# A change to a kernel

A Trainium2 kernel in raw Bass. Each change is traced through the code before it is run; then its result is given, and at the end why.

## The inputs

From the reference program:

~~~python
D_MODEL = 2048
BATCH = 1
SEQ = 256
DEPTH = 1
CHUNK = 64
D_HGRN = D_MODEL // 2
HGRN_HEAD_DIM = 128
HGRN_HEADS = D_HGRN // HGRN_HEAD_DIM
D_POOL = D_MODEL - D_HGRN
POOL_WINDOWS = (2, 4, 8, 16)
N_POOL_GROUPS = len(POOL_WINDOWS)
POOL_GROUP_DIM = D_POOL // N_POOL_GROUPS
D_IN = 4 * D_HGRN + D_POOL
D_FF = 5632
RMS_EPS = 1e-6
kernel_name = "hymba_style_hgrn2_pool_macaron_block"
_drawn_inputs = setup_inputs
def setup_inputs(seed: int = 0) -> dict:
    key = jax.random.key(seed)
    ks = jax.random.split(key, 20)
    n = jax.random.normal
    def gain(k, d):
        return 1.0 + 0.02 * n(k, (DEPTH, d), jnp.float32)
    return {
        "x": n(ks[0], (BATCH, SEQ, D_MODEL), jnp.float32),
        "ffn1_pre_g": gain(ks[1], D_MODEL),
        "ffn1_w_gate": n(ks[2], (DEPTH, D_MODEL, D_FF), jnp.float32) * D_MODEL ** -0.5,
        "ffn1_w_up": n(ks[3], (DEPTH, D_MODEL, D_FF), jnp.float32) * D_MODEL ** -0.5,
        "ffn1_w_down": n(ks[4], (DEPTH, D_FF, D_MODEL), jnp.float32) * D_FF ** -0.5,
        "ffn1_post_g": gain(ks[5], D_MODEL),
        "mix_pre_g": gain(ks[6], D_MODEL),
        "w_in": n(ks[7], (DEPTH, D_MODEL, D_IN), jnp.float32) * D_MODEL ** -0.5,
        "hgrn_lb_logits": n(ks[8], (DEPTH + 1, D_HGRN), jnp.float32),
        "hgrn_g_norm": gain(ks[9], HGRN_HEAD_DIM),
        "w_pool": n(ks[10], (DEPTH, N_POOL_GROUPS, POOL_GROUP_DIM, POOL_GROUP_DIM), jnp.float32) * POOL_GROUP_DIM ** -0.5,
        "pool_scale": gain(ks[11], D_POOL),
        "w_out": n(ks[12], (DEPTH, D_MODEL, D_MODEL), jnp.float32) * D_MODEL ** -0.5,
        "mix_post_g": gain(ks[13], D_MODEL),
        "ffn2_pre_g": gain(ks[14], D_MODEL),
        "ffn2_w_gate": n(ks[15], (DEPTH, D_MODEL, D_FF), jnp.float32) * D_MODEL ** -0.5,
        "ffn2_w_up": n(ks[16], (DEPTH, D_MODEL, D_FF), jnp.float32) * D_MODEL ** -0.5,
        "ffn2_w_down": n(ks[17], (DEPTH, D_FF, D_MODEL), jnp.float32) * D_FF ** -0.5,
        "ffn2_post_g": gain(ks[18], D_MODEL),
    }
def setup_inputs(seed=0):
    import zlib
    import numpy as np
    out = dict(_drawn_inputs(seed))
    spreads = {}
    factors = {'ffn1_pre_g': 3.28,
     'ffn1_post_g': 4.731,
     'hgrn_g_norm': 24.148,
     'pool_scale': 18.369,
     'mix_post_g': 10.977,
     'ffn2_pre_g': 18.521,
     'ffn2_post_g': 35.168}
    for name, (base, spread) in spreads.items():
        noise = np.random.default_rng([zlib.crc32(name.encode()), seed]).standard_normal(out[name].shape)
        drawn = base * np.exp(spread * noise) if base else spread * noise
        out[name] = __import__('jax').numpy.asarray(drawn.astype(out[name].dtype))
    for name, factor in factors.items():
        out[name] = (out[name] * factor).astype(out[name].dtype)
    return out
~~~

## The kernel

This version passes the check below. Parts that the changes do not touch are left out, as marked.

~~~python
import concourse.bass as bass
from concourse import mybir
from concourse.alu_op_type import AluOpType as ALU
from contextlib import ExitStack
P = 128
SEQ, D, FF = 256, 2048, 5632
TOK = SEQ // P
KC = D // P
FC = FF // P
NT = 512
FTILES = FF // NT
DN = D // NT
DH = D // 2
HEADS = DH // P
INTILES = 5 * DH // NT
# ... lines 16 to 19 left out
RING = 8
AHEAD = 5
SPLIT = 4
UNITS = {1: ((0, 0), (0, 1), (1, 0), (1, 1), (0, 2), (1, 2), (0, 3), (1, 3)),
         2: ((0, 0), (1, 0), (0, 1), (1, 1), (0, 2), (1, 2), (0, 3), (1, 3))}
# ... lines 25 to 47 stand in the diff
    LOADS.append(len(_same) + 1)
    FREED.append(_same[-1] + 1 if _same else 0)
def area(q):
    return (q + 1) % 2
T2, T4, T3, T1, B22, B11, B21 = range(7)
# ... lines 53 to 57 left out
def build(nc, x_d, g1pre_d, w1g_d, w1u_d, w1d_d, g1post_d, mixpre_d, win_d, lb_d, gnorm_d,
          wpool_d, psc_d, wout_d, mixpost_d, g2pre_d, w2g_d, w2u_d, w2d_d, g2post_d, out_d):
# ... lines 60 to 66 left out
    def at(name, kib, shape, dt=f32):
        return nc.alloc_sbuf_tensor_at(name, shape, dt, offset=base + int(kib * K))
    raw = at("raw", 0, [P, RING, 1024])
    wlo = at("wlo", 0, [P, RING, 1024], f32r)
    whi = at("whi", 32, [P, RING, 1024], f32r)
    hT = at("hT", 64, [P, FC, SEQ])
    hT_lo = at("hT_lo", 64, [P, FC, SEQ], f32r)
    hT_hi = at("hT_hi", 108, [P, FC, SEQ], f32r)
    sraw = [at("srawA", 16, [P, 7, NT]), at("srawB", 108, [P, 7, NT])]
    slo = [at("sloA", 16, [P, 7, NT], f32r), at("sloB", 108, [P, 7, NT], f32r)]
    shi = [at("shiA", 48, [P, 7, NT], f32r), at("shiB", 122, [P, 7, NT], f32r)]
    xf = at("xf", 90, [P, NS, 2, SEQ])
    Sf = at("Sf", 96, [P, 4, NS, P])
    S_hi = at("S_hi", 136, [P, 4, NS, P], f32r)
    S_lo = at("S_lo", 142, [P, 4, NS, P], f32r)
# ... lines 82 to 87 stand in the diff
    vrow = at("vrow", 204.5, [P, P])
    vcol = at("vcol", 205, [P, VROWS])
    ss = at("ss", 205.5, [P, 6, TOK, DN])
    ms = at("ms", 205.75, [P, 6, TOK])
    rr = at("rr", 205.875, [P, 6, TOK])
    mhalf = at("mhalf", 206, [P, TOK * HEADS])
    lbt = at("lbt", 206.125, [P, 6, HEADS])
    hss = at("hss", 206.375, [P, TOK, HEADS])
    hms = at("hms", 206.5, [P, TOK, HEADS])
# ... lines 97 to 103 stand in the diff
    yT_lo = hT_lo
    vrest = at("vrest", 64, [P, P])
    T = at("T", 64, [P, HEADS, SEQ])
    pooledT = at("pooledT", 64, [P, HEADS, SEQ])
# ... lines 108 to 119 left out
    with ExitStack() as ctx:
        ps = [ctx.enter_context(nc.psum_tensor(f"ps{i}", [P, NT], f32)) for i in range(8)]
        def sem(name):
            return ctx.enter_context(nc.semaphore(name))
        raw_in = [sem(f"raw_in{i}") for i in range(RING)]
        s_in = [sem("s_in_a"), sem("s_in_b")]
# ... lines 126 to 131 stand in the diff
        x_in = [sem(f"x_in{i}") for i in range(len(XCOLS))]
        vec_in, vrest_in, gain_in, mixw_in = sem("vec_in"), sem("vrest_in"), sem("gain_in"), sem("mixw_in")
        ident_ok, consts_ok = sem("ident_ok"), sem("consts_ok")
        vcol_tr, vcol_ok = sem("vcol_tr"), sem("vcol_ok")
        silu_ok, h_ok = sem("silu_ok"), sem("h_ok")
        h_tr, h_hi, h_lo = sem("h_tr"), sem("h_hi"), sem("h_lo")
        y_done, y_free, y_sq = sem("y_done"), sem("y_free"), sem("y_sq")
        ms_ok, r_ok = sem("ms_ok"), sem("r_ok")
        xn_ok, x_sq = sem("xn_ok"), sem("x_sq")
        x_tr, x_hi, x_lo = sem("x_tr"), sem("x_hi"), sem("x_lo")
        u_tr, u_hi, u_lo = sem("u_tr"), sem("u_hi"), sem("u_lo")
        dv, gp = sem("dv"), sem("gp")
        nat_ok, in_tr, in_ev, fk_ok = sem("nat_ok"), sem("in_tr"), sem("in_ev"), sem("fk_ok")
        lb_in, lb_exp = sem("lb_in"), sem("lb_exp")
        lev_ready, lev_done, s_last = sem("lev_ready"), sem("lev_done"), sem("s_last")
        o_done, o_sq, hms_ok, hr_ok, orn_ok = (sem(n) for n in ("o_done", "o_sq", "hms_ok", "hr_ok", "orn_ok"))
        pool_mm, pool_ev, wp_mm, yp_hi, yp_lo = (sem(n) for n in ("pool_mm", "pool_ev", "wp_mm", "yp_hi", "yp_lo"))
        yrec_ok, yr_tr, yr_hi, yr_lo = (sem(n) for n in ("yrec_ok", "yr_tr", "yr_hi", "yr_lo"))
        out_ok = sem("out_ok")
# ... lines 151 to 154 left out
        out_kc = list(range(KC // 2, KC)) + list(range(KC // 2))
        def flat(ap):
            return ap.rearrange("p a b -> p (a b)")
        @block.sync
        def _(sp):
            def load(g, src):
                if FREED[g]:
                    sp.wait_ge(w_used, FREED[g])
                dst = raw[:, slot(g), :]
                if src.shape[1] == 2:
                    dst = dst.rearrange("p (c f) -> p c f", c=2)
                sp.dma_start(dst, src).then_inc(raw_in[slot(g)], 16)
            def up(b, w):
                f = 0 if b == U1 else 1
                rows = [m[0].rearrange("(c p) f -> p c f", p=P) for m in w]
# ... lines 170 to 174 left out
                def sums(j, s):
                    q = NS * (j - 1) + s
                    a = area(q)
                    if q >= 2:
                        sp.wait_ge(p_done, 7 * (NQ * f + q - 1))
                    elif q == 1:
                        sp.wait_ge(w_used, b + 12)
                    sp.dma_start(sraw[a][:, T1:T1 + 2, :], part(1, PAIRS[s], j)).then_inc(s_in[a], 16)
                    sp.dma_start(sraw[a][:, B11:B11 + 2, :], part(0, PAIRS[s], j)).then_inc(s_in[a], 16)
                for h in range(16):
# ... lines 185 to 187 left out
                    if h == 11:
                        sums(1, 0)
                sums(1, 1)
                plain(1, 0)
                plain(1, 1)
                for j in range(1, FTILES):
                    plain(j, 2)
                    sums(j, 2)
                    plain(j, 3)
                    if j < FTILES - 1:
                        sums(j + 1, 0)
                    plain(j, 4)
                    if j < FTILES - 1:
# ... lines 201 to 215 stand in the diff
                sp.dma_start(x[:, :, cols], xv[:, :, cols]).then_inc(x_in[n], 16)
# ... lines 217 to 230 stand in the diff
                sp.wait_ge(xn_ok, TOK * DN * 2 + DN * t + n + w)
                sp.dma_start(ov[:, t, n * NT:(n + w) * NT], x[:, t, n * NT:(n + w) * NT]).then_inc(out_ok, 16)
            sp.wait_ge(out_ok, 16 * len(stores))
        @block.gpsimd
        def _(pool):
            count = [0]
            def link(ins):
                count[0] += 1
                ins.then_inc(gp, 1)
                pool.wait_ge(gp, count[0])
            link(nc.gpsimd.memset(ident[:], 0.0))
# ... lines 242 to 247 left out
            def load_gain(b, gain):
                pool.wait_ge(w_used, b)
                pool.dma_start(gpost[:], gain[0:1, :].broadcast_to([P, D])).then_inc(gain_in, 16)
            def token_sums(f):
# ... lines 252 to 257 left out
                a11, a12, a21, a22 = (xf[:, :, c, t * P:(t + 1) * P] for t in range(TOK) for c in range(2))
# ... lines 259 to 261 left out
                nc.gpsimd.tensor_tensor(Sf[:, 3], a12, Sf[:, 1], ALU.subtract).then_inc(sf_ok, 1)
# ... lines 263 to 267 left out
            pool.wait_ge(w_used, IN)
            pool.dma_start(gn_sb[:], gnorm_d[0:1, :].broadcast_to([P, P])).then_inc(mixw_in, 16)
# ... lines 270 to 305 left out
        def _(act):
            def hi(g):
                if g >= END:
                    return
                act.wait_ge(raw_in[slot(g)], 16 * LOADS[g])
                nc.scalar.activation(whi[:, slot(g), :], raw[:, slot(g), :], ACT.Copy).then_inc(hi_ready, 1)
# ... lines 312 to 314 left out
            def block_hi(f, j, s):
                q = NS * (j - 1) + s
                a = area(q)
                act.wait_ge(s_in[a], 32 * (NQ // 2 * f + q // 2 + 1))
                nc.scalar.activation(flat(shi[a][:, B22:B21 + 1, :]), flat(sraw[a][:, B22:B21 + 1, :]),
                                     ACT.Copy).then_inc(s_hi, 1)
            def sum_hi(f, j, s):
                q = NS * (j - 1) + s
                a = area(q)
                act.wait_ge(s_t, NQ * f + q + 1)
                nc.scalar.activation(flat(shi[a][:, T2:T1 + 1, :]), flat(sraw[a][:, T2:T1 + 1, :]),
                                     ACT.Copy).then_inc(s_hi, 1)
            squares = {x_sq: 0, y_sq: 0}
            before = []
            def square(dst, src, signal):
                if before:
                    act.wait_ge(*before[-1])
# ... lines 332 to 348 left out
            def unit_hi(step, g0, u):
# ... lines 350 to 352 left out
                for c in range(4):
                    k = 4 * n + c
                    ins = nc.scalar.activation(xT_hi[:, k, t * P:(t + 1) * P], ps[TB[u % 3]][:, c * P:(c + 1) * P],
                                               ACT.Copy, scale=vcol[:, g0 + k:g0 + k + 1])
                ins.then_inc(u_hi, 1)
            def hidden_out(f, j):
                for c in range(2):
                    act.wait_ge(h_tr, 2 * (FTILES * f + j) + 1 + c)
                    nc.scalar.activation(flat(hT[:, 4 * j + 2 * c:4 * j + 2 * c + 2, :]), ps[4 + c][:],
# ... lines 362 to 371 stand in the diff
                if j == 0:
                    act.wait_ge(r_ok, 7 if f else 1)
                for t in range(TOK):
                    nc.scalar.activation(nat[:, t, :], ps[t][:], ACT.Silu,
                                         scale=rr[:, k, t:t + 1]).then_inc(silu_ok, 1)
            def first_tile(b):
                f = 0 if b == U1 else 1
                for h in range(9 if f else 0, 16):
                    hi(b + h)
# ... lines 381 to 392 left out
                    if h == (9 if f else 14):
                        act.wait_ge(sf_ok, f + 1)
                        nc.scalar.activation(S_hi[:].rearrange("p a b c -> p (a b c)"),
                                             Sf[:].rearrange("p a b c -> p (a b c)"), ACT.Copy).then_inc(sfhi_ok, 1)
# ... lines 397 to 404 left out
            def up_tile(b, j):
# ... lines 406 to 417 left out
                act.wait_ge(p_done, 7 * (NQ * f + NS * j - 1) + 1)
                act.wait_ge(post_ok, 8 * pp)
                nc.scalar.activation(U[0][:], ps[4][:], ACT.Copy).then_inc(p1_ok, 1)
# ... lines 421 to 444 left out
            def pair_middle(k, d, b):
                act.wait_ge(y_done, 4 * d + 1)
                y_square(k, 0, 0, 0)
                y_square(k, 0, 1, 0)
                act.wait_ge(w_used, b)
                y_square(k, 0, 0, 1)
                y_square(k, 0, 1, 1)
                hi(b + AHEAD - 1)
            def pair_last(k, d, b, between):
                hi(b + 1)
                for t in range(TOK):
                    for n in range(2):
                        if t and n:
                            act.wait_ge(w_used, b)
# ... lines 459 to 490 left out
            def to_ffn2(k, b, g0):
# ... lines 492 to 499 left out
                hi(b + 4)
                unit_hi(2, g0, 2)
                hi(b + 5)
                unit_hi(2, g0, 3)
                hi(b + 6)
# ... lines 505 to 507 left out
                hi(b + 7)
                unit_square(k + 1, 2, 2)
                unit_square(k + 1, 2, 3)
                unit_hi(2, g0, 5)
                hi(b + 8)
# ... lines 513 to 528 stand in the diff
            act.wait_ge(ident_ok, 1)
            nc.scalar.activation(nat[:, 0, 0:1], ident[:, 0:1], ACT.Copy)
            act.wait_ge(vcol_ok, 1)
            x_hi_part(0, G_FFN1, 0)
            up(U1)
            down(D1, 0, 1)
            to_mixer(1, IN, G_MIX)
            for p in range(SPLIT, 8 * INTILES):
# ... lines 537 to 540 left out
                if 1 <= t <= 4 and h == 4:
                    act.wait_ge(in_tr, t)
                    dst, fn = (T, ACT.Sigmoid) if t <= 2 else (qP, ACT.Copy)
                    h0 = 4 * ((t - 1) % 2)
# ... lines 545 to 547 left out
                if p == 65:
                    act.wait_ge(lev_done, len(LEVELS) + 2)
                    for c in range(2):
                        nc.scalar.activation(S[:, 4 * c:4 * c + 4, 2 * P:3 * P],
                                             ps[6 + c][:].rearrange("p (h t) -> p h t", h=4),
                                             ACT.Copy).then_inc(s_last, 1)
# ... lines 554 to 558 left out
                if p == 73:
                    act.wait_ge(pool_mm, 1)
                    for c in range(2):
                        nc.scalar.activation(flat(pooledT[:, 2 * c:2 * c + 2, :]), ps[4 + c][:],
                                             ACT.Copy).then_inc(pool_ev, 1)
# ... lines 564 to 571 left out
                if h == 7:
                    act.wait_ge(w_used, IN + 8 * t + 8)
# ... lines 574 to 583 left out
            for i in range(2):
                for h in range(KC):
                    if i == 0 and h in (0, 4):
                        act.wait_ge(yr_tr, h // 4 + 1)
                        for c in range(2):
                            nc.scalar.activation(flat(yT_hi[:, h + 2 * c:h + 2 * c + 2, :]), ps[4 + h // 2 + c][:],
                                                 ACT.Copy).then_inc(yr_hi, 1)
# ... lines 591 to 599 left out
        def _(dve):
            count = [0]
            V = nc.vector
            def link(ins):
                count[0] += 1
                ins.then_inc(dv, 1)
                dve.wait_ge(dv, count[0])
            def lo(g):
                if g >= END:
                    return
                dve.wait_ge(hi_ready, g + 1)
                V.tensor_tensor(wlo[:, slot(g), :], raw[:, slot(g), :],
                                whi[:, slot(g), :].bitcast(f32), ALU.subtract).then_inc(lo_ready, 1)
# ... lines 613 to 615 left out
            def block_sums(f, j, s):
# ... lines 617 to 619 left out
                dve.wait_ge(s_in[a], 32 * (NQ // 2 * f + q // 2 + 1))
# ... lines 621 to 623 left out
                V.tensor_tensor(w[:, T4, :], w[:, B21, :], w[:, T2, :], ALU.subtract).then_inc(s_t, 1)
                dve.wait_ge(s_t, NQ * f + q + 1)
                dve.wait_ge(s_hi, 2 * (NQ * f + q) + 1)
                V.tensor_tensor(flat(slo[a][:, B22:B21 + 1, :]), flat(w[:, B22:B21 + 1, :]),
                                flat(shi[a][:, B22:B21 + 1, :]).bitcast(f32), ALU.subtract).then_inc(s_lo, 1)
            def sum_lo(f, j, s):
                q = NS * (j - 1) + s
                a = area(q)
                dve.wait_ge(s_hi, 2 * (NQ * f + q) + 2)
                V.tensor_tensor(flat(slo[a][:, T2:T1 + 1, :]), flat(sraw[a][:, T2:T1 + 1, :]),
                                flat(shi[a][:, T2:T1 + 1, :]).bitcast(f32), ALU.subtract).then_inc(s_lo, 1)
            def token_sums_lo(f):
                dve.wait_ge(sfhi_ok, f + 1)
                V.tensor_tensor(S_lo[:].rearrange("p a b c -> p (a b c)"), Sf[:].rearrange("p a b c -> p (a b c)"),
                                S_hi[:].rearrange("p a b c -> p (a b c)").bitcast(f32),
                                ALU.subtract).then_inc(sprep_ok, 1)
# ... lines 640 to 647 left out
            def unit_lo(step, g0, u):
                t, n = UNITS[step][u]
                dve.wait_ge(u_hi, 8 * (step - 1) + u + 1)
                for c in range(4):
                    k = 4 * n + c
                    ins = V.scalar_tensor_tensor(out=xT_lo[:, k, t * P:(t + 1) * P], in0=ps[TB[u % 3]][:, c * P:(c + 1) * P],
                                                 scalar=vcol[:, g0 + k:g0 + k + 1],
                                                 in1=xT_hi[:, k, t * P:(t + 1) * P].bitcast(f32),
                                                 op0=ALU.mult, op1=ALU.subtract)
                    if c % 2:
                        ins.then_inc(u_lo, 1)
            def mean_square(k, signal, n, t0=0, t1=TOK, over=1.0):
                dve.wait_ge(signal, n)
                link(V.tensor_reduce(out=ms[:, k, t0:t1], in_=ss[:, k, t0:t1, :], op=ALU.add, axis=AX.X))
# ... lines 662 to 670 stand in the diff
                for t in range(TOK):
                    dve.wait_ge(silu_ok, 2 * (FTILES * f + j) + t + 1)
                    V.scalar_tensor_tensor(out=nat[:, t, :], in0=ps[2 + t][:], scalar=rr[:, k, t:t + 1],
                                           in1=nat[:, t, :], op0=ALU.mult, op1=ALU.mult).then_inc(h_ok, 1)
            def combine(f, j):
                pp = (FTILES - 1) * f + j - 1
                def add(out, a, b, products, after=None):
                    dve.wait_ge(p_done, 7 * (NQ * f + NS * j - 1) + products)
                    if after is not None:
                        dve.wait_ge(post_ok, 8 * pp + after)
                    V.tensor_tensor(out[:], a[:], b[:], ALU.add).then_inc(post_ok, 1)
                dve.wait_ge(p1_ok, pp + 1)
                add(U[1], ps[6], U[0], 2)
# ... lines 684 to 747 left out
            def pair_middle(d, b):
                for n in range(2):
                    for t in range(TOK):
                        dve.wait_ge(y_sq, 8 * d + 2 * n + t + 1)
                        y_gain(d, 0, t, n)
                lo(b + AHEAD - 1)
# ... lines 754 to 799 left out
            def to_ffn2(k, b, g0):
# ... lines 801 to 833 left out
                lo(b + 8)
            def tail(d, k):
                last_gain(d, 0, 0)
                for t in range(TOK):
# ... lines 838 to 840 left out
                    dve.wait_ge(r_ok, 3 * d + 2 + t)
                    for n in range(DN):
                        residual(d, k, t, n)
# ... lines 844 to 857 stand in the diff
            x_lo_part(0, G_FFN1, 0)
            up(U1)
            down(D1, 0)
            to_mixer(1, IN, G_MIX)
            def level_pairs(tensor, m):
                return flat(tensor[:]).rearrange("p (g two m) -> p g two m", two=2, m=m)
            def take_level(li):
                m = LEVELS[li]
                dve.wait_ge(lev_done, li + 2)
                for c in range(2):
                    for q in range(4):
                        h = 4 * c + q
                        dst = S[:, h, 0:SEQ].rearrange("p (g two m) -> p g two m", two=2, m=m)[:, :, 1, :]
# ... lines 871 to 883 left out
            for p in range(SPLIT, 8 * INTILES):
                t, h = p // 8, p % 8
                if p == 7:
# ... lines 887 to 889 left out
                    V.tensor_tensor(l1, vcol[:, LB1:LB1 + 8], tmp, ALU.subtract).then_inc(lb_in, 1)
# ... lines 891 to 898 left out
                if t in (1, 2) and h == 5:
                    dve.wait_ge(in_ev, 2 * t)
                    h0 = 4 * (t - 1)
# ... lines 902 to 905 left out
                    V.tensor_scalar(flat(kR[:, h0:h0 + 4, :]), flat(T[:, h0:h0 + 4, :]), -1.0, 1.0,
                                    ALU.mult, ALU.add).then_inc(fk_ok, 1)
# ... lines 908 to 927 left out
                if p == 70:
                    dve.wait_ge(hr_ok, 1)
                    for c in range(4):
                        b, h0 = c // 2, 4 * (c % 2)
# ... lines 932 to 940 left out
                if p == 73:
                    dve.wait_ge(pool_mm, 1)
                    for c in range(2, 4):
                        V.tensor_copy(flat(pooledT[:, 2 * c:2 * c + 2, :]), ps[4 + c][:]).then_inc(pool_ev, 1)
                if p == 75:
                    dve.wait_ge(nat_ok, 18)
                    for b in range(TOK):
                        V.tensor_tensor(orn[:, b, 0:NT], orn[:, b, 0:NT], sg[:, b, 0:NT], ALU.mult).then_inc(yrec_ok, 1)
# ... lines 949 to 960 left out
            for b in range(TOK):
                V.tensor_tensor(orn[:, b, NT:DH], orn[:, b, NT:DH], sg[:, b, NT:DH], ALU.mult).then_inc(yrec_ok, 1)
            for i in range(2):
                for h in range(KC):
                    if i == 0 and h in (0, 4):
                        for c in range(2):
                            dve.wait_ge(yr_hi, h // 2 + c + 1)
                            V.tensor_tensor(flat(yT_lo[:, h + 2 * c:h + 2 * c + 2, :]), ps[4 + h // 2 + c][:],
                                            flat(yT_hi[:, h + 2 * c:h + 2 * c + 2, :]).bitcast(f32),
                                            ALU.subtract).then_inc(yr_lo, 1)
# ... lines 971 to 980 left out
        def _(pe):
            mm = nc.tensor.matmul
            def three(bank, a_hi, a_lo, s, c0, start, stop, skip=False):
                mm(bank, a_hi, whi[:, s, c0:c0 + NT], start=start, stop=False, skip_group_check=skip)
                mm(bank, a_hi, wlo[:, s, c0:c0 + NT], start=False, stop=False, skip_group_check=skip)
                return mm(bank, a_lo, whi[:, s, c0:c0 + NT], start=False, stop=stop, skip_group_check=skip)
            def narrow_half(g, n, banks):
                pe.wait_ge(lo_ready, g + 1)
                for c in range(2):
                    k = 2 * n + c
                    for t in range(TOK):
# ... lines 992 to 1000 stand in the diff
                    for h in range(2):
# ... lines 1002 to 1017 stand in the diff
                pe.wait_ge(lo_ready, b + last + 1)
# ... lines 1019 to 1025 stand in the diff
                        ins.then_inc(y_done, 1)
            def wide_split(b, order, a_hi, a_lo, between=None):
                last = len(order) - 1
                for t in range(TOK):
                    for n in range(2):
                        for h in range(last - SPLIT + 1, last + 1):
                            if between and t and n and h == last - SPLIT + 2:
# ... lines 1033 to 1039 stand in the diff
                            ins.then_inc(y_done, 1)
            def transpose_unit(step, u):
                t, n = UNITS[step][u]
                pe.wait_ge(xn_ok, 8 * (step - 1) + u + 1)
# ... lines 1044 to 1049 left out
            def first_halves():
                transpose_unit(1, 1)
                for t in range(TOK):
                    pe.wait_ge(y_free, 5 + 2 * t)
                    for h in range(SPLIT):
# ... lines 1055 to 1057 left out
                        if t == 0:
                            pe.wait_ge(lo_ready, IN + h + 1)
# ... lines 1060 to 1063 left out
                        if t:
                            ins.then_inc(w_used, 1)
# ... lines 1066 to 1071 left out
            def both_first_halves(b):
                for t in range(TOK):
                    for h in range(SPLIT):
# ... lines 1075 to 1087 left out
                        if t:
                            ins.then_inc(w_used, 1)
# ... lines 1090 to 1141 left out
            def product(n, q, start):
                a = area(q)
                k0 = 2 * PAIRS[q % NS]
                one, two = slice(0, P), slice(P, 2 * P)
                bank, col, k, rows = {1: (4, B11, k0, one), 2: (0, B21, k0 + 1, one), 3: (2, B22, 3, None),
                                      4: (1, T4, k0 + 1, two), 5: (5, T1, 0, None), 6: (6, T2, 1, None),
                                      7: (7, T3, 2, None)}[n]
                if rows is None:
                    l_hi, l_lo = S_hi[:, k, q % NS, :], S_lo[:, k, q % NS, :]
                else:
                    l_hi, l_lo = xT_hi[:, k, rows], xT_lo[:, k, rows]
                mm(ps[bank][:], l_hi, shi[a][:, col, :], start=start, stop=False, skip_group_check=True)
                mm(ps[bank][:], l_hi, slo[a][:, col, :], start=False, stop=False, skip_group_check=True)
                return mm(ps[bank][:], l_lo, shi[a][:, col, :], start=False, stop=q % NS == NS - 1,
                          skip_group_check=True)
            def products(f, j, s):
                q = NS * (j - 1) + s
                pe.wait_ge(s_lo, 2 * (NQ * f + q) + 2)
                if q == 0:
                    pe.wait_ge(sprep_ok, f + 1)
                if s == 0 and j >= 2:
                    pe.wait_ge(h_ev, 2 * (FTILES * f + j - 1))
                for n in (1, 6, 2, 7, 5, 4, 3):
                    product(n, q, s == 0 and n in (1, 5, 6, 7)).then_inc(p_done, 1)
            def plain(b, j, i):
                f = 0 if b == U1 else 1
                pp = (FTILES - 1) * f + j - 1
                for m in range(2):
                    g = b + 16 + 2 * PLAIN * (j - 1) + 2 * i + m
                    pe.wait_ge(lo_ready, g + 1)
                    for t in range(TOK):
                        if i == 0:
                            pe.wait_ge((silu_ok, h_ok)[m], 2 * (FTILES * f + j - 1) + t + 1)
                        if i == NS:
                            pe.wait_ge(post_ok, 8 * pp + (2, 5, 7, 8)[2 * m + t])
                        for c in range(2):
                            k = 2 * (NS + i) + c
                            ins = three(ps[2 * m + t][:], xT_hi[:, k, t * P:(t + 1) * P], xT_lo[:, k, t * P:(t + 1) * P],
                                        slot(g), c * NT, i == 0 and c == 0,
                                        c == 1 and (i == PLAIN - 1 or i == NS - 1 and m == 1 and t == 1), True)
                    ins.then_inc(w_used, 1)
            def up(b):
                f = 0 if b == U1 else 1
                first_tile(b)
                for j in range(1, FTILES):
                    for i in range(NS):
                        plain(b, j, i)
                        products(f, j, i)
                    plain(b, j, 3)
                    hidden(f, j - 1)
# ... lines 1192 to 1214 stand in the diff
            keep_busy(10)
            up(U1)
            down(D1, 0, lambda: transpose_unit(1, 0))
            first_halves()
            for p in range(SPLIT, 8 * INTILES):
# ... lines 1220 to 1226 left out
                narrow_half(IN + p, h, ps[2 * (t % 2):2 * (t % 2) + 2])
# ... lines 1228 to 1329 left out
~~~

## The check

Each version is built for the chip and then run in the instruction-level simulator with its race detector on. The run must end, and the outputs must be finite and agree with the reference within bounds. A version can fail by a data race, a semaphore race, a deadlock, NaN or inf, wrong values, a read of memory that it has not written, or a refusal by the build. The simulator fills memory that was never written with NaN and refuses most reads of bytes that still belong to an earlier tile. The race detector takes semaphore waits and drains, with what follows from them, as order. Queue order serves between TensorE's matmuls and transposes, except in the row-tile case below; on another engine it does not order a compute instruction's write after an earlier compute instruction's read, whatever the distance. It also counts as data races, when nothing orders them, two engines on one PSUM bank and 32-partition quadrant, reads included; two matmuls from different row tiles of one tiling mode into one bank and quadrant; and two Pool instructions in which different Q7 cores both read or both write the same 16 partitions, the cores being counted from each operand's start partition. A wait on an engine's compute instruction covers its earlier compute instructions. Most reads of SBUF or PSUM bytes last written under another tensor's name are refused, padding included.

## Change 1, to the kernel above

~~~diff
--- before.py
+++ after.py
@@ -25,23 +25,32 @@
 XCOLS = ((0, 256), (256, 512), (512, 1024), (1024, 1536), (1536, 2048))
 PAIRS = (0, 1, 2)
 PLAIN = 5
+DP, DK0 = 5, 8
+DORDER = list(range(DK0)) + list(range(DK0 + 2 * DP, FC))
+DL = len(DORDER)
+DGROUP = ((10, 15, 20, 25, 30), (9, 14, 19, 24, 29))
+HORDER = (0, 1, 4, 2, 5, 6, 3, 7, 8, 9, 10)
+HPLACE = {1: 4, 3: 2, 5: 5, 8: 6, 11: 3, 13: 7, 17: 8, 21: 9, 25: 10}
 NS = len(PAIRS)
 UP = 16 + 2 * PLAIN * (FTILES - 1)
 NQ = NS * (FTILES - 1)
 U1 = 0
 D1 = U1 + UP
-IN = D1 + 2 * FC
+IN = D1 + 2 * DL
 OUT = IN + 8 * INTILES
 U2 = OUT + 2 * KC
 D2 = U2 + UP
-END = D2 + 2 * FC
+END = D2 + 2 * DL
 def slot(g):
     for b, d in ((U1, D1), (U2, D2)):
         if b + 16 <= g < d:
             return (g - b) % 4
         if b <= g < b + 16:
             return (g - b + 4) % RING
-    return (g - (D2 if g >= D2 else D1) + 4) % RING
+        if d <= g < d + 2 * DL:
+            i, p = divmod(g - d, DL)
+            return 4 + p if p < 4 else (p + 2 * i) % 4
+    return (g - IN + 4) % RING
 LOADS, FREED = [], []
 for _g in range(END):
     _same = [i for i in range(_g) if slot(i) == slot(_g)]
@@ -82,6 +91,11 @@
     U = [at(f"U{n}", kib, [P, NT]) for n, kib in enumerate((148, 150, 30, 62))]
     xT_hi = at("xT_hi", 152, [P, KC, SEQ], f32r)
     xT_lo = at("xT_lo", 168, [P, KC, SEQ], f32r)
+    dS_hi = at("dS_hi", 156, [P, 3, DP, P], f32r)
+    dSf = at("dSf", 163.5, [P, 3, DP, P])
+    dS_lo = at("dS_lo", 163.5, [P, 3, DP, P], f32r)
+    DU = [[at(f"DU{i}{n}", kib, [P, NT]) for n, kib in enumerate(kibs)]
+          for i, kibs in enumerate(((152, 154, 172, 174), (172, 174, 176, 178)))]
     x = at("x", 184, [P, TOK, D])
     nat = at("nat", 200, [P, TOK, NT])
     ident = at("ident", 204, [P, P])
@@ -97,7 +111,7 @@
     hrr = at("hrr", 206.625, [P, TOK, HEADS])
     yg = [{tn: at(f"yg{d}{tn[0]}{tn[1]}", kib, [P, NT]) for tn, kib in
            zip(UNITS[1] if d == 0 else UNITS[2],
-               (152, 154, 200, 202, 160, 162, 164, 166) if d == 0 else (156, 158, 200, 202, 160, 162, 164, 166))}
+               (152, 154, 200, 202, 160, 162, 164, 166) if d != 1 else (156, 158, 200, 202, 160, 162, 164, 166))}
           for d in range(3)]
     gpost = at("gpost", 176, [P, D])
     yT_hi = hT_hi
@@ -126,6 +140,9 @@
         s_t, s_hi, s_lo = sem("s_t"), sem("s_hi"), sem("s_lo")
         sf_ok, sfhi_ok, sprep_ok = sem("sf_ok"), sem("sfhi_ok"), sem("sprep_ok")
         p_done, p1_ok, post_ok = sem("p_done"), sem("p1_ok"), sem("post_ok")
+        d_in, d_t, d_hi, d_lo = sem("d_in"), sem("d_t"), sem("d_hi"), sem("d_lo")
+        dsf_ok, dshi_ok, dslo_ok = sem("dsf_ok"), sem("dshi_ok"), sem("dslo_ok")
+        d_done, d_p1, d_post = sem("d_done"), sem("d_p1"), sem("d_post")
         h_ev = sem("h_ev")
         hi_ready, lo_ready = sem("hi_ready"), sem("lo_ready")
         w_used = sem("w_used")
@@ -201,15 +218,34 @@
                         sums(j + 1, 1)
                         plain(j + 1, 0)
                         plain(j + 1, 1)
-            def down(b, w, order):
+            def out_projection():
+                rows = wout_d[0].rearrange("(c p) n -> p c n", p=P)
+                for i in range(2):
+                    for n in range(KC):
+                        load(OUT + KC * i + n, rows[:, out_kc[n], 1024 * i:1024 * (i + 1)])
+            def down(f, b, w):
                 rows = w[0].rearrange("(c p) n -> p c n", p=P)
+                def sums(i, s):
+                    if s == 0:
+                        sp.wait_ge(w_used, b + DL * i + 4)
+                    else:
+                        sp.wait_ge(d_done, 7 * (DP * (2 * f + i) + s))
+                    k = DK0 + 2 * s
+                    for t, n in ((T1, 2 * i + 1), (B11, 2 * i)):
+                        sp.dma_start(sraw[0][:, t:t + 2, :], rows[:, k:k + 2, n * NT:(n + 1) * NT]).then_inc(d_in, 16)
                 for i in range(2):
-                    for n in range(len(order)):
-                        if b != OUT and i == 0 and n == 0:
-                            sp.wait_ge(p_done, 7 * NQ * (1 if b == D1 else 2))
-                        if b != OUT and i == 0 and n == 3:
-                            sp.wait_ge(post_ok, 8 * (FTILES - 1) * (1 if b == D1 else 2))
-                        load(b + len(order) * i + n, rows[:, order[n], 1024 * i:1024 * (i + 1)])
+                    for n in range(DL):
+                        if i == 0 and n == 0:
+                            sp.wait_ge(p_done, 7 * NQ * (f + 1))
+                        if i == 0 and n == 3:
+                            sp.wait_ge(post_ok, 8 * (FTILES - 1) * (f + 1))
+                        if i == 1 and n == 0:
+                            sp.wait_ge(d_done, 7 * DP * (2 * f + 1))
+                        if n == 8:
+                            sums(i, 0)
+                        if n - 4 in DGROUP[i][:-1]:
+                            sums(i, DGROUP[i].index(n - 4) + 1)
+                        load(b + DL * i + n, rows[:, DORDER[n], 1024 * i:1024 * (i + 1)])
             xv = x_d[0].rearrange("(t p) d -> p t d", p=P)
             def load_x(n):
                 cols = slice(*XCOLS[n])
@@ -217,14 +253,15 @@
             sp.dma_start(vrow[0:VEARLY, :], g1pre_d.rearrange("a (c p) -> (a c) p", p=P)).then_inc(vec_in, 16)
             load_x(0)
             up(U1, (w1g_d, w1u_d))
-            down(D1, w1d_d, list(range(FC)))
+            down(0, D1, w1d_d)
+            sp.wait_ge(d_done, 14 * DP)
             rows = win_d[0].rearrange("(c p) f -> p c f", p=P)
             for t in range(INTILES):
                 for q in range(8):
                     load(IN + 8 * t + q, rows[:, 2 * q:2 * q + 2, in_cols[t]:in_cols[t] + NT])
-            down(OUT, wout_d, out_kc)
+            out_projection()
             up(U2, (w2g_d, w2u_d))
-            down(D2, w2d_d, list(range(FC)))
+            down(1, D2, w2d_d)
             ov = out_d[0].rearrange("(t p) d -> p t d", p=P)
             stores = [(0, 0, 2), (0, 2, 2)] + [(1, n, 1) for n in range(DN)]
             for t, n, w in stores:
@@ -362,10 +399,23 @@
                                          ACT.Copy).then_inc(h_ev, 1)
             def hidden_hi(f, u):
                 act.wait_ge(h_ev, 2 * (FTILES * f + u + 1))
+                if u in (2, 3, 4):
+                    act.wait_ge(dsf_ok, f + 1)
                 act.wait_ge(p_done, 7 * NQ * (f + 1))
                 act.wait_ge(post_ok, 8 * (FTILES - 1) * (f + 1))
                 nc.scalar.activation(flat(hT_hi[:, 4 * u:4 * u + 4, :]), flat(hT[:, 4 * u:4 * u + 4, :]),
                                      ACT.Copy).then_inc(h_hi, 1)
+            def down_block_hi(f, i, s):
+                act.wait_ge(d_in, 32 * (DP * (2 * f + i) + s + 1))
+                nc.scalar.activation(flat(shi[0][:, B22:B21 + 1, :]), flat(sraw[0][:, B22:B21 + 1, :]),
+                                     ACT.Copy).then_inc(d_hi, 1)
+            def down_sum_hi(f, i, s):
+                act.wait_ge(d_t, DP * (2 * f + i) + s + 1)
+                nc.scalar.activation(flat(shi[0][:, T2:T1 + 1, :]), flat(sraw[0][:, T2:T1 + 1, :]),
+                                     ACT.Copy).then_inc(d_hi, 1)
+            def down_first_product(f, i):
+                act.wait_ge(d_done, 7 * (DP * (2 * f + i + 1) - 1) + 1)
+                nc.scalar.activation(DU[i][0][:], ps[4][:], ACT.Copy).then_inc(d_p1, 1)
             def silu(b, j):
                 f, k = (0, 0) if b == U1 else (1, 4)
                 act.wait_ge(w_used, b + 16 + 2 * PLAIN * j - 1)
@@ -513,16 +563,27 @@
                 unit_square(k + 1, 2, 4)
                 unit_square(k + 1, 2, 5)
             def down(b, d, k):
+                f = 0 if b == D1 else 1
                 for i in range(2):
-                    for h in range(FC - 1 if i == 0 else FC - SPLIT):
-                        f = 0 if b == D1 else 1
+                    for h in range(DL - 1 if i == 0 else DL - SPLIT):
+                        if i == 0 and h == 1:
+                            act.wait_ge(dsf_ok, f + 1)
+                            nc.scalar.activation(dS_hi[:].rearrange("p a b c -> p (a b c)"),
+                                                 dSf[:].rearrange("p a b c -> p (a b c)"), ACT.Copy).then_inc(dshi_ok, 1)
                         if i == 0 and h == 4:
                             hidden_out(f, FTILES - 1)
-                        hi(b + FC * i + h + AHEAD)
-                        if i == 0 and h % 4 == 1 and h // 4 + 2 < FTILES:
-                            hidden_hi(f, h // 4 + 2)
+                        s = DGROUP[i].index(h + AHEAD + 1) if h + AHEAD + 1 in DGROUP[i] else None
+                        if s is not None:
+                            down_block_hi(f, i, s)
+                        hi(b + DL * i + h + AHEAD)
+                        if s is not None:
+                            down_sum_hi(f, i, s)
+                        if i == 0 and h in HPLACE:
+                            hidden_hi(f, HPLACE[h])
+                        if h + 1 == DGROUP[i][-1]:
+                            down_first_product(f, i)
                     if i == 0:
-                        pair_middle(k, d, b + FC)
+                        pair_middle(k, d, b + DL)
             for row, vec in ((G_MIX, mixpre_d), (G_FFN2, g2pre_d), (LB0, lb_d), (PSC, psc_d)):
                 rows = vec.rearrange("a (c p) -> (a c) p", p=P)
                 act.dma_start(vrest[row - VEARLY:row - VEARLY + rows.shape[0], :], rows).then_inc(vrest_in, 16)
@@ -662,9 +723,54 @@
                 V.tensor_scalar(ms[:, k, t0:t1], ms[:, k, t0:t1], over / D, over * EPS,
                                 ALU.mult, ALU.add).then_inc(ms_ok, 1)
             def hidden_lo(f, u):
-                dve.wait_ge(h_hi, FTILES * f + u + 1)
+                dve.wait_ge(h_hi, FTILES * f + HORDER.index(u) + 1)
                 V.tensor_tensor(flat(hT_lo[:, 4 * u:4 * u + 4, :]), flat(hT[:, 4 * u:4 * u + 4, :]),
                                 flat(hT_hi[:, 4 * u:4 * u + 4, :]).bitcast(f32), ALU.subtract).then_inc(h_lo, 1)
+            def down_token_sums(f):
+                dve.wait_ge(h_ev, 2 * (FTILES * f + 5))
+                k = slice(DK0, DK0 + 2 * DP, 2), slice(DK0 + 1, DK0 + 1 + 2 * DP, 2)
+                a11, a12, a21, a22 = (hT[:, k[c], t * P:(t + 1) * P] for t in range(TOK) for c in range(2))
+                link(V.tensor_tensor(dSf[:, 0], a21, a22, ALU.add))
+                V.tensor_tensor(dSf[:, 2], a21, a11, ALU.subtract)
+                link(V.tensor_tensor(dSf[:, 1], dSf[:, 0], a11, ALU.subtract))
+                V.tensor_tensor(a21, a12, dSf[:, 1], ALU.subtract).then_inc(dsf_ok, 1)
+            def down_token_sums_lo(f):
+                dve.wait_ge(dshi_ok, f + 1)
+                V.tensor_tensor(dS_lo[:].rearrange("p a b c -> p (a b c)"), dSf[:].rearrange("p a b c -> p (a b c)"),
+                                dS_hi[:].rearrange("p a b c -> p (a b c)").bitcast(f32),
+                                ALU.subtract).then_inc(dslo_ok, 1)
+            def down_block_sums(f, i, s):
+                q = DP * (2 * f + i) + s
+                w = sraw[0]
+                dve.wait_ge(d_in, 32 * (q + 1))
+                link(V.tensor_tensor(w[:, T3:T1 + 1, :], w[:, T1:T1 + 1, :].broadcast_to([P, 2, NT]),
+                                     w[:, B22:B11 + 1, :], ALU.subtract))
+                link(V.tensor_tensor(w[:, T2, :], w[:, B22, :], w[:, T1, :], ALU.subtract))
+                V.tensor_tensor(w[:, T4, :], w[:, B21, :], w[:, T2, :], ALU.subtract).then_inc(d_t, 1)
+                dve.wait_ge(d_t, q + 1)
+                dve.wait_ge(d_hi, 2 * q + 1)
+                V.tensor_tensor(flat(slo[0][:, B22:B21 + 1, :]), flat(w[:, B22:B21 + 1, :]),
+                                flat(shi[0][:, B22:B21 + 1, :]).bitcast(f32), ALU.subtract).then_inc(d_lo, 1)
+            def down_sum_lo(f, i, s):
+                dve.wait_ge(d_hi, 2 * (DP * (2 * f + i) + s) + 2)
+                V.tensor_tensor(flat(slo[0][:, T2:T1 + 1, :]), flat(sraw[0][:, T2:T1 + 1, :]),
+                                flat(shi[0][:, T2:T1 + 1, :]).bitcast(f32), ALU.subtract).then_inc(d_lo, 1)
+            def down_combine(f, i):
+                D_U = DU[i]
+                def add(out, a, b, products, after=None):
+                    dve.wait_ge(d_done, 7 * (DP * (2 * f + i + 1) - 1) + products)
+                    if after is not None:
+                        dve.wait_ge(d_post, 8 * (2 * f + i) + after)
+                    V.tensor_tensor(out[:], a[:], b[:], ALU.add).then_inc(d_post, 1)
+                dve.wait_ge(d_p1, 2 * f + i + 1)
+                add(D_U[1], ps[6], D_U[0], 2)
+                add(ps[0], ps[0], D_U[0], 3)
+                add(D_U[2], ps[7], D_U[1], 4, after=1)
+                add(D_U[3], ps[5], D_U[1], 5, after=1)
+                add(ps[1], ps[1], D_U[2], 6, after=3)
+                add(D_U[0], ps[5], D_U[2], 6, after=3)
+                add(ps[2], ps[2], D_U[3], 7, after=4)
+                add(ps[3], ps[3], D_U[0], 7, after=6)
             def gated(b, j):
                 f, k = (0, 0) if b == U1 else (1, 4)
                 dve.wait_ge(w_used, b + 16 + 2 * PLAIN * j)
@@ -844,14 +950,25 @@
                     if t == 0:
                         last_gain(d, 1, 0)
             def down(b, d):
+                f = 0 if b == D1 else 1
+                down_token_sums(f)
                 for i in range(2):
-                    for h in range(FC - 1 if i == 0 else FC - SPLIT):
-                        lo(b + FC * i + h + AHEAD)
-                        if i == 0 and h % 4 == 1 and h // 4 + 2 < FTILES:
-                            hidden_lo(0 if b == D1 else 1, h // 4 + 2)
+                    for h in range(DL - 1 if i == 0 else DL - SPLIT):
+                        s = DGROUP[i].index(h + AHEAD + 1) if h + AHEAD + 1 in DGROUP[i] else None
+                        if s is not None:
+                            down_block_sums(f, i, s)
+                        lo(b + DL * i + h + AHEAD)
+                        if s is not None:
+                            down_sum_lo(f, i, s)
+                        if i == 0 and h == 1:
+                            down_token_sums_lo(f)
+                        if i == 0 and h in HPLACE:
+                            hidden_lo(f, HPLACE[h])
+                        if h + 1 == DGROUP[i][-1]:
+                            down_combine(f, i)
                     if i == 0:
                         dve.wait_ge(gain_in, 16 * (d + 1))
-                        pair_middle(d, b + FC)
+                        pair_middle(d, b + DL)
             dve.wait_ge(vcol_tr, 1)
             V.tensor_copy(vcol[:, 0:VEARLY], ps[0][:, 0:VEARLY]).then_inc(vcol_ok, 1)
             dve.wait_ge(vcol_ok, 1)
@@ -992,9 +1109,9 @@
                         ins = three(banks[t][:], xT_hi[:, k, t * P:(t + 1) * P], xT_lo[:, k, t * P:(t + 1) * P],
                                     slot(g), c * NT, k == 0, k == KC - 1)
                 ins.then_inc(w_used, 1)
-            def wide(g, n, t, k, a_hi, a_lo, start=False, stop=False):
+            def wide(g, n, t, k, a_hi, a_lo, start=False, stop=False, skip=False):
                 return three(ps[2 * n + t][:], a_hi[:, k, t * P:(t + 1) * P], a_lo[:, k, t * P:(t + 1) * P],
-                             slot(g), n * NT, start, stop)
+                             slot(g), n * NT, start, stop, skip)
             def wide_start(b, order, a_hi, a_lo, ready):
                 for n in range(2):
                     ready(n)
@@ -1002,16 +1119,19 @@
                         if n == 0:
                             pe.wait_ge(lo_ready, b + h + 1)
                         for t in range(TOK):
-                            ins = wide(b + h, n, t, order[h], a_hi, a_lo, start=h == 0)
+                            ins = wide(b + h, n, t, order[h], a_hi, a_lo, start=h == 0, skip=True)
                         if n:
                             ins.then_inc(w_used, 1)
-            def wide_halves(b, order, a_hi, a_lo, before, h0, h1):
+            def wide_halves(b, order, a_hi, a_lo, before, h0, h1, closed=None):
                 for h in range(h0, h1):
-                    before(h)
+                    joined = before(h)
                     pe.wait_ge(lo_ready, b + h + 1)
                     for n in range(2):
                         for t in range(TOK):
-                            ins = wide(b + h, n, t, order[h], a_hi, a_lo)
+                            if joined is not None:
+                                pe.wait_ge(d_post, 8 * joined + (2, 5, 7, 8)[2 * n + t])
+                            ins = wide(b + h, n, t, order[h], a_hi, a_lo, skip=True,
+                                       stop=h == closed and n == 1 and t == 1)
                     ins.then_inc(w_used, 1)
             def wide_end(b, order, a_hi, a_lo):
                 last = len(order) - 1
@@ -1019,7 +1139,7 @@
                 for n in range(2):
                     for h in (last - 1, last):
                         for t in range(TOK):
-                            ins = wide(b + h, n, t, order[h], a_hi, a_lo, stop=h == last)
+                            ins = wide(b + h, n, t, order[h], a_hi, a_lo, stop=h == last, skip=True)
                         if n:
                             ins.then_inc(w_used, 1)
                     if n == 0:
@@ -1033,7 +1153,7 @@
                                 between()
                             if not t and not n:
                                 pe.wait_ge(lo_ready, b + h + 1)
-                            ins = wide(b + h, n, t, order[h], a_hi, a_lo, stop=h == last)
+                            ins = wide(b + h, n, t, order[h], a_hi, a_lo, stop=h == last, skip=True)
                             if t and n:
                                 ins.then_inc(w_used, 1)
                         if not (t and n):
@@ -1192,23 +1312,55 @@
                     plain(b, j, 4)
             def second_pair(d, b):
                 return lambda n: pe.wait_ge(y_free, 8 * d + 2 + 2 * n)
+            def down_product(n, i, s, first, last):
+                k0 = DK0 + 2 * s
+                one, two = slice(0, P), slice(P, 2 * P)
+                bank, col, k, rows = {1: (4, B11, k0, one), 2: (0, B21, k0 + 1, one), 3: (2, B22, k0, two),
+                                      4: (1, T4, k0 + 1, two), 5: (5, T1, 0, None), 6: (6, T2, 1, None),
+                                      7: (7, T3, 2, None)}[n]
+                if rows is None:
+                    l_hi, l_lo = dS_hi[:, k, s, :], dS_lo[:, k, s, :]
+                else:
+                    l_hi, l_lo = hT_hi[:, k, rows], hT_lo[:, k, rows]
+                mm(ps[bank][:], l_hi, shi[0][:, col, :], start=first and n in (1, 5, 6, 7), stop=False,
+                   skip_group_check=True)
+                mm(ps[bank][:], l_hi, slo[0][:, col, :], start=False, stop=False, skip_group_check=True)
+                return mm(ps[bank][:], l_lo, shi[0][:, col, :], start=False, stop=last, skip_group_check=True)
+            def down_products(f, d, i, s):
+                q = DP * (2 * f + i) + s
+                pe.wait_ge(d_lo, 2 * q + 2)
+                if s == 0 and i == 0:
+                    pe.wait_ge(dslo_ok, f + 1)
+                    pe.wait_ge(h_ev, 2 * FTILES * (f + 1))
+                if s == 0 and i == 1:
+                    pe.wait_ge(y_sq, 8 * d + 4)
+                if i == 0:
+                    pe.wait_ge(h_lo, FTILES * f + HORDER.index((DK0 + 2 * s) // 4) + 1)
+                for n in (1, 6, 2, 7, 5, 4, 3):
+                    down_product(n, i, s, s == 0, s == DP - 1).then_inc(d_done, 1)
             def down(b, d, last):
                 f = 0 if b == D1 else 1
-                order = list(range(FC))
                 pe.wait_ge(h_lo, FTILES * f + 1)
                 def ready(n):
                     pe.wait_ge((silu_ok, h_ok)[n], 2 * FTILES * (f + 1))
+                def group_before(i, h):
+                    if h in DGROUP[i]:
+                        s = DGROUP[i].index(h)
+                        down_products(f, d, i, s)
+                        if s == DP - 1:
+                            return 2 * f + i
                 def before(h):
                     if h == 3:
                         hidden(f, FTILES - 1)
-                    if h % 4 == 0:
-                        pe.wait_ge(h_lo, FTILES * f + h // 4 + 1)
-                wide_start(b, order, hT_hi, hT_lo, ready)
-                wide_halves(b, order, hT_hi, hT_lo, before, 2, FC - 2)
-                wide_end(b, order, hT_hi, hT_lo)
-                wide_start(b + FC, order, hT_hi, hT_lo, second_pair(d, b))
-                wide_halves(b + FC, order, hT_hi, hT_lo, lambda h: None, 2, FC - SPLIT)
-                wide_split(b + FC, order, hT_hi, hT_lo, last)
+                    if h == 4 or h >= 8 and (h == 8 or DORDER[h] % 4 == 0):
+                        pe.wait_ge(h_lo, FTILES * f + HORDER.index(DORDER[h] // 4) + 1)
+                    return group_before(0, h)
+                wide_start(b, DORDER, hT_hi, hT_lo, ready)
+                wide_halves(b, DORDER, hT_hi, hT_lo, before, 2, DL - 2, DGROUP[0][-1] - 1)
+                wide_end(b, DORDER, hT_hi, hT_lo)
+                wide_start(b + DL, DORDER, hT_hi, hT_lo, second_pair(d, b))
+                wide_halves(b + DL, DORDER, hT_hi, hT_lo, lambda h: group_before(1, h), 2, DL - SPLIT, DGROUP[1][-1] - 1)
+                wide_split(b + DL, DORDER, hT_hi, hT_lo, last)
             pe.wait_ge(ident_ok, 1)
             pe.wait_ge(vec_in, 16)
             nc.tensor.transpose(ps[0][:, 0:VEARLY], vrow[0:VEARLY, :], ident[0:VEARLY, 0:VEARLY]).then_inc(vcol_tr, 1)
~~~

### Trace

1. The hunks, in order.
- Constants: `DP=5`, `DK0=8`, `DORDER`, `DL=34`, `DGROUP`, `HORDER`, `HPLACE`; `IN` and `END` move; `slot` gains a down branch.
- Buffers: `dS_hi` at 156, `dSf`/`dS_lo` at 163.5, `DU` at 152, 154, 172, 174 and 172 to 178.
- `yg` for d=2 moves from 156/158 to 152/154.
- Ten new semaphores.
- SP: `down` split into `out_projection` and `down` with `sums`, plus a `d_done` wait before the `IN` loads.
- ACT: `hidden_hi` gate, three new helpers, new loop.
- DVE: token sums, block sums, combine, new loop.
- PE: `skip`, `closed`, `joined`, `down_product(s)`, new waits in `down`.

2. Slots. `DORDER` is 0..7 and 18..43. For i=0, p=0..3 use slots 4..7, p=4 uses 0, p=33 uses 1. For i=1, p=0..3 use 4..7, p=4 uses 2, p=7 uses 1. So raw 16..32 KiB and whi 48..64 KiB are free between p=4 and the end of the half, and area A (16..30 and 48..62) lives there. Does a sum load hit live slots? `sp.wait_ge(w_used, b + DL * i + 4)` holds it until the four slices are consumed. Does a slice load hit live area A? i=1, n=0 waits `7 * DP * (2 * f + 1)` on `d_done`, and `IN` waits `14 * DP`=70. For f=1, n=0 waits on `p_done` for the up products and n=3 on `post_ok` for `U[2]`/`U[3]`. All closed. `IN` starts at slot 4 and U2 is congruent to 0 mod 8, so slots follow on.

3. New buffers against xT. `dS_hi` is 3·5·128·4=7680 bytes, 156..163.5; `dSf` ends at 171. May PE still read xT when the DVE writes `dSf`? `gated` waits `w_used` of b+16+10j; for j=10 that is b+116=`D1`, the last `up` matmul. PE needs the `h_ok` of j=10 for the n=1 matmuls of `wide_start` in `down`, and DVE `down` has no `gated`, so it ran before. ACT's `dS_hi` write follows `dsf_ok`. `dS_lo` over `dSf` is the same shape, elementwise, after ACT's read (`dshi_ok`).

4. `DU` and neighbours. `DU[0]` at 152/154 meets `yg`: PE waits `d_post` 8 before its last plain slices, then `y_done`, ACT squares, `y_sq`, then DVE writes `yg`; ordered. `DU[1]` at 176..180 lies on `gpost[0:1024]`, whose readers are `y_gain(d, 0, t, n)` for n=0,1. Those are earlier on the DVE, and the write follows several `dv` and `d_t` waits, which cover earlier reads. Columns 1024..2047 at 180..184 are untouched. `last_gain`'s body is left out; its use of gpost is not visible. ACT writes `DU[1][0]` at 172 after d_done of half 1, which PE reaches after `d_post` 8 of half 0. `yg` at 160..168 is for n=2,3, written after second-half `y_done`, after the last `dS` read.

5. Token sums. h_ev of 2·(11f+5) covers k=0..19; used k are 8..17. S1=a21+a22, then S3'=a21−a11, then S2=S1−a11 linked, which covers both earlier reads of a21; then a21 is overwritten with a12−S2. `hidden_hi` for u=2,3,4 waits `dsf_ok`, so hT_hi and hT_lo at k0, rows two, hold S4. `down_product` 3 uses exactly `(2, B22, k0, two)`. No plain slice uses k=8..17. The other products: A11·B11, A12·B21, A22·T4, S1·T1, S2·T2, S3'·T3.

6. Signs. Loaded T1=B12 and B22 follow, B11 and B21 follow. T3=B12−B22 and T1=B12−B11, T2=B22−T1, T4=B21−T2. S3' and T3 are both negated; T4 negated turns the subtraction into an addition into ps[1]. Combine: DU1=P1+P6, ps0 gets P1, DU2=DU1+P7, DU3=DU1+P5, ps1 gets DU2, DU0=P5+DU2, ps2 gets DU3, ps3 gets DU0. That is C11, C21, C12, C22 in banks 2n+t. The `after` counts 1, 1, 3, 3, 4, 6 match the producing adds (1, 1, 3, 3, 4, 6); the DU0 overwrite follows both reads through `d_post` 3.

7. h_lo counting. `HORDER` is 0,1,4,2,5,6,3,7..10 and `HPLACE` issues 4,2,5,6,3,7,8,9,10 at h=1,3,5,8,11,13,17,21,25, the same order. PE: h=8 is k=18, u=4, count 3; h=10 is k=20, u=5, count 5; h=30 is k=40, count 11, issued at h=25. Groups s=0,1 need u=2 (count 4), s=2,3 need u=3 (7), s=4 needs u=4 (3). The calls for u=0,1 are in left-out lines.

8. Deadlock, first half. SP loads sums 0 before n=8 after PE finishes slice 3. ACT h=4 does `hidden_out` (PE transposes at h=3), block_hi, hi(9), sum_hi; DVE mirrors it. PE group 0 before h=10 needs d_lo 2, dslo_ok, h_ev 22: all earlier. Sums 1 at n=14 waits d_done 7; ACT consumes it at h=9, after what group 0 needs. Last group before h=30, prepared at h=24. At h=29 ACT first does hi(b+34), whose load waits for all 35 products, and only then copies ps[4]. Do those products await the copy? `down_products` has no `d_p1` wait, so they finish, then the copy, combine, and plain h=30 proceed.

9. Second half. Sums 0 at n=8, ACT at h=3, group before h=9; y_sq of 8d+4 comes from `pair_middle`, earlier on ACT. Sums 1 at n=13. Last group at 29, prepared at h=23, copied at h=28; h=29 does hi of `IN`, after the copy. The last hi is b+2·34, as in the earlier shape.

10. PSUM. Banks 4 and 5 of `hidden` are read before group 0 by h_ev. ps[6], ps[7] were read by `up`'s combine, awaited through `post_ok`. In the last group bank 4 has one product, so ACT's read meets no write. ps[0], ps[1], ps[2] are combined after products 3, 6, 7, and PE's next plain writes wait 2, 5, 7, 8. Each group is stopped before the DVE read: ps[3] through `closed` (29 and 28), the others through `last`. Later plain adds run without `start` onto set bits; the Trainium skill's PSUM page says engine writes leave them set, so they accumulate.

11. In-place area. slo[0] shares sraw[0]'s bytes: B columns are overwritten after d_t and d_hi 2q+1, T columns after d_hi 2q+2. The reload waits on PE's d_done. d_in gains 32 per group, with no two groups in flight, so each wait has one way to be met. shi[0] rewrites wait on d_in, hence d_done.

12. Forecast. No fault follows from the printed lines. The riskiest access is `DU[1]` over gpost and the in-place a21; they are closed by the earlier `y_gain` reads with later DVE waits, and by `dsf_ok`. Remaining doubt lies in left-out bodies (`last_gain`, gain loads, end of `up`). The version is expected to pass.

Verdict before the run: it passes the check (chance of passing: 80 in 100).

### Result

The version deadlocked.

~~~text
DeadlockException: Deadlock detected!
simulate(): machine quiescent with 47 timeline(s) still parked — deadlock:
  core 0 I-10024: parked on SemWait { wait: SyncWait { sync_type: semaphore, id: 128, ant_name: Some("d_post"), wait_mode: sem_ge_imm, wait_value: Some(10), wait_reg: None }, receive_overhead_ns: 29 }
  core 0 I-10046:
~~~

## Trying a fix

The parked wait is `d_post` for 10, which is 8 * 1 + 2: PE at h=29 of the first down projection's second half, before its first joined slice, needs the second add. The rest of the message is cut. DVE calls `down_combine` at h=28, but only after `lo(b + DL * i + h + AHEAD)` for p=33. That slice uses slot (33 + 2) % 4 = 3, the slot of p=29. Its load therefore waits for `w_used` of p=29, which PE gives after the joined waits: a circle. ACT's `down_first_product` likewise stands behind `hi` of p=33. The change set the four-slot rotation and this order. The repair puts copy and combine before the lookahead conversion, on both engines; the same move serves the first half and the second down projection.

~~~diff
--- before.py
+++ after.py
@@ -576,4 +576,6 @@
                         if s is not None:
                             down_block_hi(f, i, s)
+                        if h + 1 == DGROUP[i][-1]:
+                            down_first_product(f, i)
                         hi(b + DL * i + h + AHEAD)
                         if s is not None:
@@ -581,6 +583,4 @@
                         if i == 0 and h in HPLACE:
                             hidden_hi(f, HPLACE[h])
-                        if h + 1 == DGROUP[i][-1]:
-                            down_first_product(f, i)
                     if i == 0:
                         pair_middle(k, d, b + DL)
@@ -958,4 +958,6 @@
                         if s is not None:
                             down_block_sums(f, i, s)
+                        if h + 1 == DGROUP[i][-1]:
+                            down_combine(f, i)
                         lo(b + DL * i + h + AHEAD)
                         if s is not None:
@@ -965,6 +967,4 @@
                         if i == 0 and h in HPLACE:
                             hidden_lo(f, HPLACE[h])
-                        if h + 1 == DGROUP[i][-1]:
-                            down_combine(f, i)
                     if i == 0:
                         dve.wait_ge(gain_in, 16 * (d + 1))
~~~

Before h=28, slices through p=32 and the last group's operands are converted, so PE can finish its products without p=33. ACT then copies, DVE combines, PE consumes p=29, and p=33 can load. In the first half the move waits only on products whose slices are ready too. No count or address changes. The remaining risk is a race or value fault after the old stopping point, in the use of `gpost` or other left-out lines. Chance of passing: 77 in 100.

The patched version passed the check.

The run confirms that the order of copy, combine and prefetch was the whole fault under this check; the patched version was not run on a chip. It cures the fault, since the circular wait is gone and no check is touched. In the first half the move was not needed, and there the prefetch of the next half's p=0 now queues behind the combine. The ACT and DVE moves were not tested apart.

## Why change 1 failed

The rule that decides is that an engine meets its waits in program order, so nothing behind a blocked prefetch can release it. The Trainium skill's PSUM page gives the ScalarE and VectorE queues as strict FIFO and matmuls as starting in program order. Before the change the slices rotated over eight slots: the prefetch at h needed only slice h-3 consumed, and no matmul of `down` waited on a combine done within `down`.

The Trainium skill's page on debugging hangs lists unsatisfiable semaphore waits as a cause, so a chip would hang too (not run).

The trace in hindsight. Step 9 failed. It wrote "copied at h=28; h=29 does hi of `IN`, after the copy" and so checked the call that follows the copy. The call before it, `hi` at h=28, was not run through `slot` and `FREED`.

Step 2 had the modulo-four slots of the half, and `AHEAD` is 5. Together they make a prefetch inside the rotation need slice h+1 consumed.

Step 8 did test this order for the first half and was right there: the copy stood at h=29, and `hi(b+34)` is the next half's p=0 in slot 4, outside the rotation, whose load needs only the products and an early slice. That conclusion does not carry over, because `DGROUP` puts the last group at 29 in the second half instead of 30, and the prefetch before that copy is still inside the rotation.

Step 12's forecast fell with step 9. The `d_post` counts of step 6 and the `HORDER` counts of step 7 hold, and the patched version leaves them as they were.

To carry over. When a consumer is made to wait on work that its producers do after a prefetch, compute for each half which slice frees the prefetched slot. A lookahead of five over four slots makes that the very next slice, so where that slice, or one before it, waits for the work, the work must precede the prefetch, or the lookahead or the rotation must change.
